# Splitting the attention score phase into two single-bank steps and retuning the chain latencies

A Trainium2 kernel in Tile, reviewed for correctness before it was run.

## The reference

~~~python
import jax, jax.numpy as jnp
from jax import lax
import numpy as np
D_MODEL = 1024
BATCH = 1
SEQ = 2048
DEPTH = 1
CONV_WIDTH = D_MODEL
CONV_KERNEL = 31
HEAD_DIM = 64
N_Q_HEADS = 16
N_KV_HEADS = 4
GROUP = N_Q_HEADS // N_KV_HEADS
ATTN_WIDTH = N_Q_HEADS * HEAD_DIM
KV_WIDTH = N_KV_HEADS * HEAD_DIM
WINDOW = 128
BLOCK = 128
ROPE_THETA = 10000.0
RMS_EPS = 1e-5
LN_EPS = 1e-5
N_BRANCHES = 2
SECTION_WIDTHS = (
    2 * CONV_WIDTH,
    CONV_WIDTH,
    ATTN_WIDTH,
    KV_WIDTH,
    KV_WIDTH,
    ATTN_WIDTH,
    N_BRANCHES * D_MODEL,
)
SPLIT_POINTS = tuple(int(v) for v in np.cumsum(SECTION_WIDTHS)[:-1])
IN_WIDTH = sum(SECTION_WIDTHS)
kernel_name = "hybrid_conformer_conv_swa_sink_gated_block"
def rmsnorm(x, g):
    xf = x.astype(jnp.float32)
    y = xf * lax.rsqrt(jnp.mean(xf * xf, axis=-1, keepdims=True) + RMS_EPS)
    return (y * g.astype(jnp.float32)).astype(x.dtype)
def layernorm(x, g, b):
    xf = x.astype(jnp.float32)
    mu = jnp.mean(xf, axis=-1, keepdims=True)
    var = jnp.mean(jnp.square(xf - mu), axis=-1, keepdims=True)
    y = (xf - mu) * lax.rsqrt(var + LN_EPS)
    return (y * g.astype(jnp.float32) + b.astype(jnp.float32)).astype(x.dtype)
def rope(t, pos):
    inv_freq = ROPE_THETA ** (-jnp.arange(0, HEAD_DIM, 2, dtype=jnp.float32) / HEAD_DIM)
    ang = pos.astype(jnp.float32)[:, None] * inv_freq[None, :]
    cos = jnp.cos(ang)[None, :, None, :]
    sin = jnp.sin(ang)[None, :, None, :]
    tf = t.astype(jnp.float32)
    t1, t2 = jnp.split(tf, 2, axis=-1)
    out = jnp.concatenate([t1 * cos - t2 * sin, t2 * cos + t1 * sin], axis=-1)
    return out.astype(t.dtype)
def conformer_conv(glu_in, w_dw, b_dw, ln_g, ln_b):
    a, b = jnp.split(glu_in, 2, axis=-1)
    h = a * jax.nn.sigmoid(b)
    h = lax.conv_general_dilated(
        h, w_dw[:, None, :].astype(h.dtype), window_strides=(1,),
        padding=[(CONV_KERNEL - 1, 0)],
        dimension_numbers=("NWC", "WIO", "NWC"),
        feature_group_count=CONV_WIDTH) + b_dw
    h = layernorm(h, ln_g, ln_b)
    return jax.nn.silu(h)
def sliding_window_attention(q, k, v, sinks):
    B, S = q.shape[0], q.shape[1]
    nb = S // BLOCK
    qb = q.reshape(B, nb, BLOCK, N_KV_HEADS, GROUP, HEAD_DIM)
    def band(t):
        tb = t.reshape(B, nb, BLOCK, N_KV_HEADS, HEAD_DIM)
        prev = jnp.pad(tb, ((0, 0), (1, 0), (0, 0), (0, 0), (0, 0)))[:, :-1]
        return jnp.concatenate([prev, tb], axis=2)
    kb, vb = band(k), band(v)
    scores = jnp.einsum("bnqhgd,bnkhd->bnhgqk", qb, kb).astype(jnp.float32) * (HEAD_DIM ** -0.5)
    qi = jnp.arange(BLOCK)[:, None]
    kj = jnp.arange(2 * BLOCK)[None, :]
    rel = qi + BLOCK - kj
    in_window = (rel >= 0) & (rel < WINDOW)
    key_pos = jnp.arange(nb)[:, None, None] * BLOCK - BLOCK + kj[None]
    mask = in_window[None] & (key_pos >= 0)
    scores = jnp.where(mask[None, :, None, None], scores, jnp.float32(-1e30))
    sink = sinks.astype(jnp.float32).reshape(N_KV_HEADS, GROUP)[None, None, :, :, None, None]
    m = jnp.maximum(jnp.max(scores, axis=-1, keepdims=True), sink)
    p = jnp.exp(scores - m)
    denom = jnp.sum(p, axis=-1, keepdims=True) + jnp.exp(sink - m)
    probs = (p / denom).astype(v.dtype)
    out = jnp.einsum("bnhgqk,bnkhd->bnqhgd", probs, vb)
    return out.reshape(B, S, ATTN_WIDTH)
def setup_inputs(seed: int = 0) -> dict:
    key = jax.random.key(seed)
    ks = jax.random.split(key, 13)
    f32 = jnp.float32
    x = jax.random.normal(ks[0], (BATCH, SEQ, D_MODEL), f32)
    norm_g = 1.0 + 0.02 * jax.random.normal(ks[1], (DEPTH, D_MODEL), f32)
    w_in = jax.random.normal(ks[2], (DEPTH, D_MODEL, IN_WIDTH), f32) * D_MODEL ** -0.5
    conv_dw_w = jax.random.normal(ks[3], (DEPTH, CONV_KERNEL, CONV_WIDTH), f32) * CONV_KERNEL ** -0.5
    conv_dw_b = 0.02 * jax.random.normal(ks[4], (DEPTH, CONV_WIDTH), f32)
    conv_ln_g = 1.0 + 0.02 * jax.random.normal(ks[5], (DEPTH, CONV_WIDTH), f32)
    conv_ln_b = 0.02 * jax.random.normal(ks[6], (DEPTH, CONV_WIDTH), f32)
    w_conv_out = jax.random.normal(ks[7], (DEPTH, CONV_WIDTH, D_MODEL), f32) * CONV_WIDTH ** -0.5
    attn_sinks = 0.5 * jax.random.normal(ks[8], (DEPTH, N_Q_HEADS), f32)
    w_attn_out = jax.random.normal(ks[9], (DEPTH, ATTN_WIDTH, D_MODEL), f32) * ATTN_WIDTH ** -0.5
    w_out = jax.random.normal(ks[10], (DEPTH, D_MODEL, D_MODEL), f32) * D_MODEL ** -0.5
    final_norm_g = 1.0 + 0.02 * jax.random.normal(ks[11], (D_MODEL,), f32)
    return {"x": x, "norm_g": norm_g, "w_in": w_in, "conv_dw_w": conv_dw_w,
            "conv_dw_b": conv_dw_b, "conv_ln_g": conv_ln_g, "conv_ln_b": conv_ln_b,
            "w_conv_out": w_conv_out, "attn_sinks": attn_sinks, "w_attn_out": w_attn_out,
            "w_out": w_out, "final_norm_g": final_norm_g}
def reference(x, norm_g, w_in, conv_dw_w, conv_dw_b, conv_ln_g, conv_ln_b,
              w_conv_out, attn_sinks, w_attn_out, w_out, final_norm_g):
    B, S = x.shape[0], x.shape[1]
    pos = jnp.arange(S, dtype=jnp.int32)
    for l in range(DEPTH):
        h = rmsnorm(x, norm_g[l])
        proj = jnp.einsum("bsd,de->bse", h, w_in[l])
        glu_in, conv_gate, q, k, v, attn_gate, merge_logits = jnp.split(proj, SPLIT_POINTS, axis=-1)
        c = conformer_conv(glu_in, conv_dw_w[l], conv_dw_b[l], conv_ln_g[l], conv_ln_b[l])
        y_conv = jnp.einsum("bsc,cd->bsd", c * jax.nn.silu(conv_gate), w_conv_out[l])
        q = rope(q.reshape(B, S, N_Q_HEADS, HEAD_DIM), pos)
        k = rope(k.reshape(B, S, N_KV_HEADS, HEAD_DIM), pos)
        v = v.reshape(B, S, N_KV_HEADS, HEAD_DIM)
        a = sliding_window_attention(q, k, v, attn_sinks[l])
        y_attn = jnp.einsum("bsa,ad->bsd", a * jax.nn.silu(attn_gate), w_attn_out[l])
        gates = jax.nn.sigmoid(merge_logits)
        g_conv, g_attn = jnp.split(gates, 2, axis=-1)
        merged = g_conv * y_conv + g_attn * y_attn
        x = x + jnp.einsum("bsd,de->bse", merged, w_out[l])
    return rmsnorm(x, final_norm_g)
_drawn_inputs = setup_inputs
def setup_inputs(seed=0):
    import zlib
    import numpy as np
    out = dict(_drawn_inputs(seed))
    spreads = {}
    factors = {'norm_g': 8.0,
     'conv_dw_b': 25.215,
     'conv_ln_g': 108.55,
     'conv_ln_b': 106.38,
     'attn_sinks': 200.0,
     'final_norm_g': 22.616}
    for name, (base, spread) in spreads.items():
        noise = np.random.default_rng([zlib.crc32(name.encode()), seed]).standard_normal(out[name].shape)
        drawn = base * np.exp(spread * noise) if base else spread * noise
        out[name] = __import__('jax').numpy.asarray(drawn.astype(out[name].dtype))
    for name, factor in factors.items():
        out[name] = (out[name] * factor).astype(out[name].dtype)
    return out
~~~

## The kernel before

This version passed the check below.

~~~python
from collections import deque
from contextlib import ExitStack
from itertools import cycle
import numpy as np
import concourse.bass as bass
import concourse.tile as tile
from concourse import mybir
from concourse._compat import with_exitstack
from concourse.masks import make_identity
F32 = mybir.dt.float32
F32R = mybir.dt.float32r
I32 = mybir.dt.int32
AF = mybir.ActivationFunctionType
ALU = mybir.AluOpType
AX = mybir.AxisListType
P = 128
S = 2048
D = 1024
KC = D // P
T = 1024
NSWEEP = S // T
NB = T // P
TH = 512
TAPS = 31
HALO = TAPS - 1
HD = 64
NH = 16
NKV = 4
GQ = NH // NKV
C_GLU_A, C_GLU_B, C_CGATE, C_Q, C_K, C_V, C_AGATE, C_MC, C_MA = (
    0, 1024, 2048, 3072, 4096, 4352, 4608, 5632, 6656)
HH = HD // 2
E_Q, E_K = 3072 // P, 4096 // P
NR = TAPS + 4
EPS = 1e-5
NEG = -1e30
MM_US = 0.2275
LN_LAT = (14.0, 24.0)
LN_EVERY = 1.6
GLU_AFTER = (0, 6, 12, 16, 19, 22, 25, 28)
ROPE_EVERY = 3.2
CONV_EVERY = 2.4
ATT_EVERY = 13.8
LAT = (22.0, 16.0)
PRIO = 60
SCALE = HD ** -0.5
@with_exitstack
def hybrid_block(ctx: ExitStack, tc: tile.TileContext, x, par_d, w_in, w_conv, sinks, w_attn, w_out,
                 fin_g, rope_t, out):
    nc = tc.nc
    pe, act, dve, pool = nc.tensor, nc.scalar, nc.vector, nc.gpsimd
    const = ctx.enter_context(tc.tile_pool(name="const", bufs=1))
    slots = ctx.enter_context(tc.tile_pool(name="slots", bufs=1))
    stage = ctx.enter_context(tc.tile_pool(name="stage", bufs=4))
    work = ctx.enter_context(tc.tile_pool(name="work", bufs=2))
    mm_ps = ctx.enter_context(tc.tile_pool(name="mm_ps", bufs=4, space=bass.MemoryType.PSUM))
    tp_ps = ctx.enter_context(tc.tile_pool(name="tp_ps", bufs=2, space=bass.MemoryType.PSUM))
    cv_ps = ctx.enter_context(tc.tile_pool(name="cv_ps", bufs=1, space=bass.MemoryType.PSUM))
    dram = ctx.enter_context(tc.tile_pool(name="dram", bufs=1, space=bass.MemoryType.DRAM))
    x2, out2 = x[0], out[0]
    wout = w_out[0].rearrange("(k p) e -> p k e", p=P)
    def f(ap):
        return ap.bitcast(F32)
    H = [f"h{i}" for i in range(16)]
    A = [f"a{i}" for i in range(16)]
    C = [f"c{i}" for i in range(8)]
    WIDE = set(C) | {"a14"}
    def slot(tag, shape, dt, name):
        n = int(np.prod(shape[1:]))
        full = HALO + T + 2 if tag in WIDE else 1024
        t = slots.tile([P, full], dt, tag=tag, name=name)
        v = t[:, 0:n]
        if len(shape) == 3:
            v = v.rearrange("p (a b) -> p a b", b=shape[2])
        elif len(shape) == 4:
            v = v.rearrange("p (a b c) -> p a b c", b=shape[2], c=shape[3])
        return v
    def t2k(name, dt=F32):
        return work.tile([P, TH], dt, tag="t2k", name=name, bufs=5)
    rot = {}
    def next_of(key, tags):
        rot.setdefault(key, cycle(range(len(tags))))
        return tags[next(rot[key])]
    def load_first(half):
        xs = []
        for j in range(4):
            r0 = (4 * half + j) * P
            xs.append(slot(A[7 * half + j], [P, D], F32, f"xf{half}_{j}"))
            nc.sync.dma_start(out=xs[-1], in_=x2[r0:r0 + P, :])
        return xs
    x_first = load_first(0)
    ident_r = const.tile([P, P], F32R, name="ident_r")
    ident = f(ident_r)
    ident_0 = slot(A[4], [P, P], F32, "ident_0")
    make_identity(nc, ident_0)
    dve.tensor_copy(out=ident_r, in_=ident_0)
    ones_0 = slot(A[5], [P, P], F32, "ones_0")
    dve.memset(ones_0, 1.0 / D)
    ones = const.tile([P, P], F32R, name="ones")
    dve.tensor_copy(out=ones, in_=ones_0)
    causal = const.tile([P, P], F32, name="causal")
    dve.memset(causal, 1.0)
    pool.affine_select(out=causal, in_=causal, pattern=[[-1, P]], compare_op=ALU.is_ge, fill=0.0,
                       base=0, channel_multiplier=1)
    causal_i = causal.bitcast(I32).unsqueeze(1).broadcast_to([P, 2, P])
    eps = const.tile([P, 2], F32, name="eps_t")
    dve.memset(eps, EPS)
    act.activation(out=eps[:, 1:2], in_=eps[:, 0:1], func=AF.Sqrt)
    eps = eps[:, 0:1]
    sink_bc = const.tile([P, NH], F32, name="sink_bc")
    nsink = const.tile([P, NH], F32, name="nsink")
    nc.sync.dma_start(out=sink_bc, in_=sinks.partition_broadcast(P).rearrange("p o h -> p (o h)"))
    dve.tensor_scalar(out=nsink, in0=sink_bc, scalar1=-1.0, scalar2=None, op0=ALU.mult)
    par = const.tile([P, KC, NR], F32, name="par")
    nc.sync.dma_start(out=par, in_=par_d)
    def tap(c, j):
        return par[:, c, j:j + 1]
    g_norm = par[:, :, TAPS:TAPS + 1]
    def cbias(c):
        return par[:, c, TAPS + 1:TAPS + 2]
    def lng(c):
        return par[:, c, TAPS + 2:TAPS + 3]
    def lnb(c):
        return par[:, c, TAPS + 3:TAPS + 4]
    glu_halo = const.tile([P, KC, HALO], F32, name="glu_halo")
    dve.memset(glu_halo, 0.0)
    spill = {n: dram.tile([NSWEEP * KC, P, T], F32, name=f"d_{n}")
             for n in ("ag", "cg", "ma", "mc")}
    d_q = dram.tile([2, 2, P, S // P, GQ, P], F32, name="d_q")
    d_k = dram.tile([2, 2, P, S], F32, name="d_k")
    d_a = dram.tile([NSWEEP * KC, P, 2, T], F32, name="d_a")
    d_v = dram.tile([2, 2, S // P, P, 2, 2 * HD], F32, name="d_v")
    v_last = const.tile([P, 2, P], F32, name="v_last")
    dve.memset(v_last, 0.0)
    class Line:
        t = 0.0
        late = []
        bg = deque()
        soon = deque()
        bg_t = 0.0
        every = 2.0
        def spend(self, us):
            self.t += us
            if self.soon:
                self.soon.popleft()()
            while True:
                if self.bg and self.bg_t <= self.t:
                    self.bg.popleft()()
                    self.bg_t += self.every
                    continue
                if not self.bg:
                    self.bg_t = max(self.bg_t, self.t)
                due = sorted((c for c in self.late if c[0] <= self.t), key=lambda c: c[0])
                for c in due:
                    if c[2]():
                        self.late.remove(c)
                        self.step(c[1], c[2])
                        break
                else:
                    return
        def step(self, chain, ok):
            with tc.high_priority(offset=2 * PRIO):
                got = next(chain, None)
            if got is not None:
                self.t += got[0]
                self.late.append((self.t + got[1], chain, ok))
        def start(self, chain, ok=lambda: True):
            self.step(chain, ok)
        def after(self, us, chain, ok):
            self.late.append((self.t + us, chain, ok))
        def finish_bg(self):
            while self.bg:
                self.bg.popleft()()
        def finish(self):
            self.finish_bg()
            while self.late:
                self.t = max(self.t, min(c[0] for c in self.late))
                self.spend(0.1)
        def run(self, items):
            held = None
            for item in items:
                item[0]()
                if held is not None:
                    for us in held[1]():
                        self.spend(us)
                held = item
            for us in held[1]():
                self.spend(us)
            self.finish()
    line = Line()
    n_w = 84
    d_lo = dram.tile([n_w, 2, P, 4, P], F32, name="d_lo")
    lo_at, lo_stored = {}, set()
    def split_lo(out_, full, hi, eng):
        eng.tensor_tensor(out=out_, in0=full, in1=f(hi), op=ALU.subtract)
    def load_w(src, name):
        parts = []
        at = lo_at.setdefault((src.tensor.name, src.offset), len(lo_at))
        for kh in range(2):
            raw = stage.tile([P, 4, P], F32, tag="raw", name=f"raw_{name}{kh}")
            nc.sync.dma_start(out=raw, in_=src[:, 4 * kh:4 * kh + 4, :])
            hi = stage.tile([P, 4, P], F32R, tag="whi", name=f"whi_{name}{kh}")
            lo = stage.tile([P, 4, P], F32R, tag="wlo", name=f"wlo_{name}{kh}")
            act.copy(hi, raw)
            if (at, kh) in lo_stored:
                nc.sync.dma_start(out=f(lo), in_=d_lo[at, kh])
            else:
                split_lo(lo, raw, hi, pool)
            parts.append((hi, lo))
        def keep(kh):
            if (at, kh) not in lo_stored:
                lo_stored.add((at, kh))
                nc.sync.dma_start(out=d_lo[at, kh], in_=f(parts[kh][1]))
        return lambda k: (parts[k // 4][0][:, k % 4, :], parts[k // 4][1][:, k % 4, :]), keep
    def project(src, rhs, name, evac, halves=(0, 1)):
        got = {}
        def prefetch():
            got["w"] = load_w(src, name)
        def blocks():
            for half in halves:
                ps = mm_ps.tile([P, TH], F32, tag="mm", name=f"mm_{name}{half}")
                for k in range(KC):
                    whi, wlo = got["w"][0](k)
                    r = rhs(k, half)
                    for i, (a, b) in enumerate(((whi, r[:, 0, :]), (whi, r[:, 1, :]), (wlo, r[:, 0, :]))):
                        pe.matmul(out=ps, lhsT=a, rhs=b, start=(k == 0 and i == 0),
                                  stop=(k == KC - 1 and i == 2))
                    if k == KC - 1:
                        with tc.high_priority(offset=PRIO):
                            evac(half, ps)
                    if half == halves[-1] and k % 4 == 3:
                        got["w"][1](k // 4)
                    yield 3 * MM_US
        def by_halves():
            return [project(src, rhs, f"{name}{h}", evac, (h,)) for h in range(2)]
        return prefetch, blocks, by_halves
    def put_split(dst, src32, lo_eng):
        act.copy(dst[:, 0, :], src32)
        split_lo(dst[:, 1, :], src32, dst[:, 0, :], lo_eng)
    def make_tiles(tags, half, name):
        return [slot(tags[half * 8 + k], [P, 2, TH], F32R, f"{name}{half}_{k}") for k in range(KC)]
    raw_tags = cycle(("raw", "whi", "wlo"))
    def raw_tile(name):
        return stage.tile([P, TH], F32, tag=next(raw_tags), name=name)
    def build_h(s, b, tiles):
        r0 = s * T + b * P
        xt, ss = [], work.tile([P, 2], F32, tag="ss", name=f"ss{s}_{b}")
        for i in range(2):
            xh = raw_tile(f"x{s}_{b}_{i}")
            nc.sync.dma_start(out=xh, in_=x2[r0:r0 + P, i * TH:(i + 1) * TH])
            act.activation(out=t2k(f"sq{s}_{b}_{i}"), in_=xh, func=AF.Square,
                           accum_out=ss[:, i:i + 1])
            xt.append(xh)
        rs = work.tile([P, 2], F32, tag="rs", name=f"rs{s}_{b}")
        dve.tensor_tensor(out=rs[:, 0:1], in0=ss[:, 0:1], in1=ss[:, 1:2], op=ALU.add)
        act.activation(out=rs[:, 1:2], in_=rs[:, 0:1], func=AF.Sqrt, bias=eps, scale=1.0 / D)
        dve.reciprocal(out=rs[:, 0:1], in_=rs[:, 1:2])
        for i in range(2):
            dve.tensor_scalar(out=xt[i], in0=xt[i], scalar1=rs[:, 0:1], scalar2=None, op0=ALU.mult)
        yield 0.0, 8.0
        for i in range(2):
            tp = tp_ps.tile([P, 4, P], F32, tag="tp", name=f"tpx{s}_{b}_{i}")
            for j in range(4):
                pe.transpose(out=tp[:, j, :], in_=xt[i][:, j * P:(j + 1) * P], identity=ident)
            hs = t2k(f"hs{s}_{b}_{i}").rearrange("p (a b) -> p a b", b=P)
            dve.tensor_tensor(out=hs, in0=tp, in1=g_norm[:, 4 * i:4 * i + 4, :].broadcast_to([P, 4, P]),
                              op=ALU.mult)
            c0 = (b % 4) * P
            for j in range(4):
                dst = tiles[4 * i + j]
                act.copy(dst[:, 0, c0:c0 + P], hs[:, j, :])
                split_lo(dst[:, 1, c0:c0 + P], hs[:, j, :], dst[:, 0, c0:c0 + P], dve)
            yield 0.44, (1.0 if i == 0 else 0.0)
    h_tags = [H, H[8:16] + A[0:8]]
    a_tags = [A, H[0:8] + A[8:16]]
    ht = [make_tiles(h_tags[0], 0, "hT0_"), None]
    def build_h_first(half, xs):
        ss = work.tile([P, 2, 4], F32, tag="ss0", name=f"ssf{half}")
        for j in range(4):
            xt = xs[j]
            sq = slot(C[j], [P, D], F32, f"sqf{half}_{j}")
            act.activation(out=sq, in_=xt, func=AF.Square, accum_out=ss[:, 0, j:j + 1])
            act.activation(out=ss[:, 1, j:j + 1], in_=ss[:, 0, j:j + 1], func=AF.Sqrt, bias=eps,
                           scale=1.0 / D)
            dve.reciprocal(out=ss[:, 0, j:j + 1], in_=ss[:, 1, j:j + 1])
            dve.tensor_scalar(out=xt, in0=xt, scalar1=ss[:, 0, j:j + 1], scalar2=None, op0=ALU.mult)
        yield 0.0, 6.0
        if half == 1:
            ht[1] = make_tiles(h_tags[0], 1, "hT0_")
        for k in range(KC):
            tp = tp_ps.tile([P, 4, P], F32, tag="tp", name=f"tpf{half}_{k}")
            for j in range(4):
                pe.transpose(out=tp[:, j, :], in_=xs[j][:, k * P:(k + 1) * P], identity=ident)
            d = ht[half][k].rearrange("p a (j t) -> p a j t", t=P)
            act.activation(out=d[:, 0], in_=tp, func=AF.Copy, scale=g_norm[:, k, :])
            dve.scalar_tensor_tensor(out=d[:, 1], in0=tp, scalar=g_norm[:, k, :], in1=f(d[:, 0]),
                                     op0=ALU.mult, op1=ALU.subtract)
            yield 0.44, 0.8
    def program():
        for s in range(NSWEEP):
            yield from sweep(s)
    def sweep(s):
        AT, HT = a_tags[s], h_tags[s]
        hT = ht if s == 0 else list(ht)
        def h_rhs(k, half):
            return hT[half][k]
        glu_slot = [C[7], C[6], AT[14], C[7], C[6], AT[14], C[7], AT[14]]
        glu, cv, acc, conv_done = {}, {}, {}, []
        csum = work.tile([P, T], F32, tag="ln0", name=f"csum{s}", bufs=1)
        def conv_ops(c):
            ops = []
            def first():
                acc[c] = cv_ps.tile([P, T], F32, tag="acc", name=f"acc{s}_{c}")
                dve.tensor_scalar(out=acc[c], in0=glu[c][:, 0:T], scalar1=tap(c, 0), scalar2=cbias(c),
                                  op0=ALU.mult, op1=ALU.add)
            def nxt(j):
                to = acc[c]
                if j == TAPS - 1:
                    to = cv[c] = slot(C[c], [P, T], F32, f"cv{s}_{c}")
                dve.scalar_tensor_tensor(out=to, in0=glu[c][:, j:j + T], scalar=tap(c, j),
                                         in1=acc[c], op0=ALU.mult, op1=ALU.add)
                if j == TAPS - 1:
                    if not conv_done:
                        pool.tensor_copy(out=csum, in_=cv[c])
                    else:
                        pool.tensor_tensor(out=csum, in0=csum, in1=cv[c], op=ALU.add)
                    conv_done.append(c)
                    if len(conv_done) == KC:
                        line.start(ln_chain())
            ops.append(first)
            for j in range(1, TAPS):
                ops.append(lambda j=j: nxt(j))
            return ops
        def glu_items(c):
            def ev_b(half, ps):
                if half == 0:
                    glu[c] = slot(glu_slot[c], [P, HALO + T], F32, f"glu{s}_{c}")
                    pool.tensor_copy(out=glu[c][:, 0:HALO], in_=glu_halo[:, c, :])
                o = HALO + half * TH
                act.activation(out=glu[c][:, o:o + TH], in_=ps, func=AF.Sigmoid)
            def ev_a(half, ps):
                g = glu[c][:, HALO + half * TH:HALO + (half + 1) * TH]
                dve.tensor_tensor(out=g, in0=ps, in1=g, op=ALU.mult)
                if half == 1:
                    if s + 1 < NSWEEP:
                        pool.tensor_copy(out=glu_halo[:, c, :], in_=glu[c][:, T:T + HALO])
                    line.bg.extend(conv_ops(c))
            return [project(w_in[C_GLU_B // P + c], h_rhs, f"gb{s}_{c}", ev_b),
                    project(w_in[C_GLU_A // P + c], h_rhs, f"ga{s}_{c}", ev_a)]
        stored = set()
        def gate_item(kind, col, func, e):
            def ev(half, ps):
                g = t2k(f"{kind}{s}_{e}_{half}")
                act.activation(out=g, in_=ps, func=func if kind == "ag" else AF.Copy)
                nc.sync.dma_start(out=spill[kind][s * KC + e, :, half * TH:(half + 1) * TH], in_=g)
                if half == 1:
                    stored.add((kind, e))
            return project(w_in[col // P + e], h_rhs, f"{kind}{s}_{e}", ev)
        def load_gate(kind, e, half):
            g = t2k(f"l{kind}{s}_{e}_{half}")
            nc.sync.dma_start(out=g, in_=spill[kind][s * KC + e, :, half * TH:(half + 1) * TH])
            act.activation(out=g, in_=g, func=AF.Silu if kind == "cg" else AF.Sigmoid)
            return g
        cs = {}
        def load_rope():
            for half in range(2):
                cs[half] = slot(AT[11 + half], [P, 2, TH], F32, f"cs{s}_{half}")
                t0 = s * T + half * TH
                nc.sync.dma_start(out=cs[half], in_=rope_t[:, :, t0:t0 + TH])
        def rope_items(name, e, store):
            first = {}
            def ev_a(half, ps):
                t = first[half] = slot(AT[4 + half], [P, 2, TH], F32, f"ra{s}_{name}_{half}")
                dve.tensor_tensor(out=t[:, 0, :], in0=ps, in1=cs[half][:, 0, :], op=ALU.mult)
                dve.tensor_tensor(out=t[:, 1, :], in0=ps, in1=cs[half][:, 1, :], op=ALU.mult)
            def ev_b(half, ps):
                a = first[half]
                b = slot(next_of("rb", [AT[6], AT[13]]), [P, 2, TH], F32, f"rb{s}_{name}_{half}")
                dve.tensor_tensor(out=b[:, 1, :], in0=ps, in1=cs[half][:, 1, :], op=ALU.mult)
                dve.tensor_tensor(out=b[:, 0, :], in0=ps, in1=cs[half][:, 0, :], op=ALU.mult)
                pool.tensor_tensor(out=a[:, 0, :], in0=a[:, 0, :], in1=b[:, 1, :], op=ALU.subtract)
                pool.tensor_tensor(out=a[:, 1, :], in0=a[:, 1, :], in1=b[:, 0, :], op=ALU.add)
                for i in range(2):
                    hl = slot(next_of("hl", AT[7:11]), [P, 2, TH], F32R, f"hl{s}_{name}_{half}_{i}")
                    put_split(hl, a[:, i, :], dve)
                    store(i, half, f(hl))
            return [project(w_in[e], h_rhs, f"{name}a{s}", ev_a),
                    project(w_in[e + 1], h_rhs, f"{name}b{s}", ev_b)]
        def store_k(i, half, hl):
            t0 = s * T + half * TH
            nc.sync.dma_start(out=d_k[:, i, :, t0:t0 + TH].rearrange("a p t -> p a t"), in_=hl)
        def store_q(r):
            def store(i, half, hl):
                b0 = s * NB + 4 * half
                for a in range(2):
                    nc.sync.dma_start(out=d_q[a, i, :, b0:b0 + 4, r, :],
                                      in_=hl[:, a, :].rearrange("p (b t) -> p b t", t=P))
            return store
        def v_item(i):
            def chain(half, vs):
                yield 0.0, 7.0
                tp = tp_ps.tile([P, 4, P], F32, tag="tp", name=f"tpv{s}_{i}_{half}")
                for j in range(4):
                    pe.transpose(out=tp[:, j, :], in_=vs[:, j * P:(j + 1) * P], identity=ident)
                vf, d = (t2k(f"{n}{s}_{i}_{half}").rearrange("p (b c) -> p b c", c=P) for n in ("vf", "vd"))
                act.copy(vf, tp)
                dve.tensor_tensor(out=d[:, 1:4], in0=tp[:, 1:4], in1=vf[:, 0:3], op=ALU.subtract)
                dve.tensor_tensor(out=d[:, 0], in0=tp[:, 0], in1=v_last[:, i], op=ALU.subtract)
                act.copy(v_last[:, i], vf[:, 3])
                b0 = s * NB + 4 * half
                for n, full in enumerate((tp, d)):
                    to = slot(next_of("hl", AT[7:11]), [P, 4, 2, 2 * HD], F32R, f"v{'td'[n]}{s}_{i}_{half}")
                    part = full.rearrange("p b (g d) -> p b g d", d=HD)
                    act.copy(to[:, :, :, 0:HD], part)
                    split_lo(to[:, :, :, HD:], part, to[:, :, :, 0:HD], dve)
                    nc.sync.dma_start(out=d_v[n, i, b0:b0 + 4].rearrange("b p g d -> p b g d"), in_=f(to))
                yield 0.44, 0.0
            def ev(half, ps):
                vs = t2k(f"vs{s}_{i}_{half}")
                act.copy(vs, ps)
                line.start(chain(half, vs))
            return project(w_in[C_V // P + i], h_rhs, f"v{i}{s}", ev)
        vg = {}
        def load_v(n):
            if n >= NKV * NB:
                return
            g, b = divmod(n, NB)
            blk = s * NB + b
            t = vg[n // 4] = slot(AT[15], [P, 2, 4, 2 * HD], F32R, f"vg{s}_{n}")
            j0 = 1 if blk == 0 else 0
            nc.sync.dma_start(out=f(t[:, 0, j0:]),
                              in_=d_v[0, g // 2, blk - 1 + j0:blk + 3, :, g % 2].rearrange("b p d -> p b d"))
            nc.sync.dma_start(out=f(t[:, 1]),
                              in_=d_v[1, g // 2, blk:blk + 4, :, g % 2].rearrange("b p d -> p b d"))
        done, qk = {}, {}
        def load_qk(n):
            if n >= NKV * NB:
                return
            g, b = divmod(n, NB)
            blk = s * NB + b
            t = slot(next_of("qk", AT[11:13]), [P, 2, 4 * P], F32R, f"qk{s}_{n}")
            q, k = t[:, 0, :].rearrange("p (r t) -> p r t", t=P), t[:, 1, :].rearrange("p (a t) -> p a t", a=2)
            qk[n] = (q, k)
            fs = slice(g * HH, (g + 1) * HH)
            for i in range(4):
                nc.sync.dma_start(out=f(q[i * HH:(i + 1) * HH]), in_=d_q[i // 2, i % 2, fs, blk, :, :])
            k0 = max(blk - 1, 0) * P
            nk = (blk + 1) * P - k0
            for i in range(4):
                nc.sync.dma_start(out=f(k[i * HH:(i + 1) * HH, :, 2 * P - nk:]),
                                  in_=d_k[:, i % 2, fs, k0:k0 + nk].rearrange("a p t -> p a t"))
        begun = set()
        def attention(n):
            g, b = divmod(n, NB)
            begun.add(n)
            u = f"{s}_{g}_{b}"
            blk = s * NB + b
            first = blk == 0
            q, k = qk.pop(n)
            load_qk(n + 1)
            scs = []
            for h in range(GQ):
                if h % 2 == 0:
                    scs.append(tp_ps.tile([P, 2, 2, P], F32, tag="tp", name=f"sc{u}_{h // 2}"))
                sc = scs[-1][:, h % 2]
                for j in range(2):
                    if first:
                        o, r = sc[:, 1, :], k[:, j, P:]
                    else:
                        o, r = sc, k[:, j]
                    pe.matmul(out=o, lhsT=q[:, h, :], rhs=r, start=(j == 0), stop=(j == 1))
            ss = slot(next_of("ss", AT[4:7] + AT[13:14]), [P, 1024], F32, f"ss{u}")
            sb = ss[:, 0:512].rearrange("p (h q) -> p h q", q=P)
            oT, ga = (ss[:, c:c + 256].rearrange("p (a q) -> p a q", q=P) for c in (512, 768))
            if first:
                pool.memset(sb, NEG)
            for i, sc in enumerate(scs):
                part = sb[:, 2 * i:2 * i + 2, :]
                if not first:
                    act.copy(part, sc[:, :, 0, :])
                dve.copy_predicated(out=part, mask=causal_i, data=sc[:, :, 1, :])
            st = work.tile([P, 6, GQ], F32, tag="st", name=f"st{u}", bufs=4)
            mx, ngm, es, den, rinv, dlt = (st[:, i, :] for i in range(6))
            hd = slice(g * GQ, (g + 1) * GQ)
            dve.tensor_reduce(out=mx, in_=sb, axis=AX.X, op=ALU.max, negate=True)
            dve.scalar_tensor_tensor(out=ngm, in0=mx, scalar=SCALE, in1=nsink[:, hd], op0=ALU.mult,
                                     op1=ALU.min)
            dve.tensor_tensor(out=dlt, in0=sink_bc[:, hd], in1=ngm, op=ALU.add)
            act.activation(out=es, in_=dlt, func=AF.Exp)
            for h in range(GQ):
                act.activation(out=sb[:, h, :], in_=sb[:, h, :], func=AF.Exp, scale=SCALE,
                               bias=ngm[:, h:h + 1], accum_out=den[:, h:h + 1])
            dve.tensor_tensor(out=den, in0=den, in1=es, op=ALU.add)
            dve.reciprocal(out=rinv, in_=den)
            for h in range(GQ):
                act.activation(out=sb[:, h, :], in_=sb[:, h, :], func=AF.Copy, scale=rinv[:, h:h + 1])
            yield 0.96, LAT[0]
            tpp = tp_ps.tile([P, GQ, P], F32, tag="tp", name=f"tpp{u}")
            for h in range(GQ):
                pe.transpose(out=tpp[:, h, :], in_=sb[:, h, :], identity=ident)
            e2 = slice(s * KC + 2 * g, s * KC + 2 * g + 2)
            qs = slice(b * P, (b + 1) * P)
            nc.sync.dma_start(out=ga, in_=spill["ag"][e2, :, qs].rearrange("c p q -> p c q"))
            pt = slot(next_of("pt", AT[7:9]), [P, 2, GQ, P], F32R, f"pt{u}")
            act.copy(pt[:, 0], tpp)
            split_lo(pt[:, 1], tpp, pt[:, 0], dve)
            if first:
                seq = [(0, 1, pt)]
            else:
                pc = slot(next_of("pc", AT[9:11]), [P, 2, GQ, P], F32R, f"pc{u}")
                pool.affine_select(out=pc, in_=f(pt), pattern=[[0, 2], [0, GQ], [1, P]],
                                   compare_op=ALU.is_ge, fill=0.0, base=0, channel_multiplier=-1)
                seq = [(0, b % 4, pt), (1, b % 4, pc)]
            yield 0.44, LAT[1]
            ov = tp_ps.tile([P, GQ, P], F32, tag="tp", name=f"ov{u}")
            nm = 2 * len(seq)
            for i in range(nm):
                w, j, pp = seq[i // 2]
                pe.matmul(out=ov, lhsT=vg[n // 4][:, w, j], rhs=pp[:, i % 2], start=(i == 0), stop=(i == nm - 1))
            if n % 4 == 3:
                load_v(n + 1)
            ovp = ov.rearrange("p (i r) q -> p i r q", r=2)
            for r, own, other in ((0, slice(0, HD), slice(HD, P)), (1, slice(HD, P), slice(0, HD))):
                act.copy(oT[own], ovp[other, :, r, :])
                dve.tensor_tensor(out=oT[own], in0=ovp[own, :, r, :], in1=oT[own], op=ALU.add)
            pool.tensor_tensor(out=oT, in0=oT, in1=ga, op=ALU.mult)
            hl = sb.rearrange("p (l c) q -> p l c q", c=2)
            act.copy(hl[:, 0].bitcast(F32R), oT)
            split_lo(hl[:, 1].bitcast(F32R), oT, hl[:, 0], pool)
            for i in range(2):
                nc.sync.dma_start(out=d_a[e2, :, i, qs].rearrange("c p q -> p c q"), in_=hl[:, i])
            done[n] = True
            yield nm * MM_US, 0.0
        def start_attention():
            load_qk(0)
            load_v(0)
            for n in range(NKV * NB):
                line.after(22.0 + n * ATT_EVERY, attention(n),
                           lambda n=n: n not in begun or ("ag", 2 * (n // NB) + 1) in stored)
            line.every = CONV_EVERY
            start_tail()
        ln = {}
        def ln_parts(src, name):
            parts = []
            for half in range(2):
                full = src[:, half * TH:(half + 1) * TH]
                hi, lo = (t2k(f"{name}{p}{s}_{half}", F32R) for p in "hl")
                act.copy(hi, full)
                split_lo(lo, full, hi, dve)
                parts.append((hi, lo))
            return parts
        def ln_stats(parts, name):
            st = []
            for half in range(2):
                st.append(tp_ps.tile([P, TH], F32, tag="tp", name=f"{name}{s}_{half}"))
                for i in range(2):
                    pe.matmul(out=st[half], lhsT=ones, rhs=parts[half][i], start=(i == 0), stop=(i == 1))
            return st
        def ln_center(c):
            dve.tensor_tensor(out=cv[c], in0=cv[c], in1=ln["mu"], op=ALU.subtract)
            if c == 0:
                ln["v"] = work.tile([P, T], F32, tag="ln0", name=f"vsum{s}", bufs=1)
            for half in range(2):
                hs = slice(half * TH, (half + 1) * TH)
                if c == 0:
                    act.activation(out=ln["v"][:, hs], in_=cv[c][:, hs], func=AF.Square)
                else:
                    q = t2k(f"sq{s}_{c}_{half}")
                    act.activation(out=q, in_=cv[c][:, hs], func=AF.Square)
                    dve.tensor_tensor(out=ln["v"][:, hs], in0=ln["v"][:, hs], in1=q, op=ALU.add)
        def ln_recip(i):
            r = ln["r"][:, i * (T // 4):(i + 1) * (T // 4)]
            dve.reciprocal(out=r, in_=r)
        def ln_apply(c):
            dve.tensor_tensor(out=cv[c], in0=cv[c], in1=ln["r"], op=ALU.mult)
            act.activation(out=cv[c], in_=cv[c], func=AF.Silu, scale=lng(c), bias=lnb(c))
        def ln_chain():
            parts = ln_parts(csum, "csum")
            yield 0.0, LN_LAT[0]
            st = ln_stats(parts, "lnmu")
            ln["mu"] = slot(AT[14], [P, T], F32, f"mu{s}")
            for half in range(2):
                act.copy(ln["mu"][:, half * TH:(half + 1) * TH], st[half])
            line.every = LN_EVERY
            line.bg.extend([lambda c=c: ln_center(c) for c in range(KC)])
            line.bg.append(lambda: line.start(ln_chain2()))
            yield 4 * MM_US, 0.0
        def ln_chain2():
            parts = ln_parts(ln["v"], "vsum")
            yield 0.0, LN_LAT[1]
            st = ln_stats(parts, "lnvar")
            ln["r"] = work.tile([P, T], F32, tag="ln0", name=f"rstd{s}", bufs=1)
            for half in range(2):
                act.activation(out=ln["r"][:, half * TH:(half + 1) * TH], in_=st[half], func=AF.Sqrt, bias=eps)
            work_ops = [lambda i=i: ln_recip(i) for i in range(4)]
            line.bg.extend(work_ops + [lambda c=c: ln_apply(c) for c in range(KC)])
            line.late.append((line.t, u_chain(), lambda: len(uT) > 0))
            yield 4 * MM_US, 0.0
        aT, uT = [[None] * KC, [None] * KC], []
        def gated(dst, kind, e, half, other):
            g = load_gate(kind, e, half)
            dve.tensor_tensor(out=g, in0=g, in1=other(), op=ALU.mult)
            put_split(dst, g, dve)
        def a_op(e, h):
            aT[h][e] = slot(AT[8 * h + e], [P, 2, TH], F32R, f"aT{s}_{h}_{e}")
            nc.sync.dma_start(out=f(aT[h][e]), in_=d_a[s * KC + e, :, :, h * TH:(h + 1) * TH])
        a_ops = [lambda e=e, h=h: a_op(e, h) for h in range(2) for e in range(KC)]
        def u_op(e, h):
            gated(uT[h][e], "cg", e, h, lambda: cv[e][:, h * TH:(h + 1) * TH])
            stored.add(("u", e, h))
        def u_chain():
            for e in range(KC):
                line.bg.extend([lambda e=e, h=h: u_op(e, h) for h in range(2)])
            return
            yield
        def a_chain():
            for op in a_ops:
                op()
                yield 0.0, 1.5
        def start_tail():
            line.late.append((line.t, a_chain(), lambda: NKV * NB - 1 in done))
        def start_u():
            uT.extend(make_tiles(HT, h, f"uT{s}_") for h in range(2))
        gates = [gate_item("ag", C_AGATE, AF.Silu, e) for e in range(KC)]
        gates += [gate_item("cg", C_CGATE, AF.Silu, e) for e in range(KC)]
        gates += [gate_item("ma", C_MA, AF.Sigmoid, e) for e in range(KC)]
        gates += [gate_item("mc", C_MC, AF.Sigmoid, e) for e in range(KC)]
        line.every = ROPE_EVERY
        def ahead(item, work):
            def blocks():
                work()
                yield from item[1]()
            return item[0], blocks
        others = rope_items("k", E_K, store_k) + [v_item(i) for i in range(2)]
        for r in range(GQ):
            others += rope_items(f"q{r}_", E_Q + 2 * r, store_q(r))
        nqkv = len(others)
        others += gates
        glu_after = list(GLU_AFTER)
        load_rope()
        if s == 0:
            halves = [item[2]() for item in glu_items(0) + others[:1]]
            halves[0][0][0]()
            xs = load_first(1)
            for _ in build_h_first(0, x_first):
                pass
            line.start(build_h_first(1, xs))
            for half in range(2):
                for i, item in enumerate(halves):
                    yield ((lambda: None) if half == i == 0 else item[half][0],) + item[half][1:]
            glu_after.pop(0)
        for i, item in enumerate(others):
            todo = [item] if s or i else []
            if glu_after and i == glu_after[0]:
                glu_after.pop(0)
                todo = glu_items(KC - 1 - len(glu_after)) + todo
            if i == nqkv:
                todo[0] = ahead(todo[0], start_attention)
            yield from todo
        mp = {}
        def ya_item(e, first):
            def ev(half, ps):
                if half == 0:
                    if ("u", e, 1) not in stored:
                        line.finish()
                    mp[e] = slot(C[e], [P, T], F32, f"mp{s}_{e}")
                g = load_gate("ma", e, half)
                dve.tensor_tensor(out=mp[e][:, half * TH:(half + 1) * TH], in0=ps, in1=g, op=ALU.mult)
            prefetch, blocks, _ = project(w_attn[e], lambda k, half: aT[half][k],
                                       f"ya{s}_{e}", ev)
            if not first:
                return prefetch, blocks
            def first_blocks():
                start_u()
                if None in aT[0] + aT[1]:
                    line.finish()
                yield from blocks()
            return prefetch, first_blocks
        mT = []
        def yc_item(e):
            def ev(half, ps):
                if not mT:
                    mT.extend(make_tiles(AT, h, f"mT{s}_") for h in range(2))
                g = load_gate("mc", e, half)
                dve.tensor_tensor(out=g, in0=ps, in1=g, op=ALU.mult)
                pool.tensor_tensor(out=g, in0=g, in1=mp[e][:, half * TH:(half + 1) * TH], op=ALU.add)
                put_split(mT[half][e], g, dve)
            return project(w_conv[e], lambda k, half: uT[half][k], f"yc{s}_{e}", ev)
        yield ya_item(0, True)
        for e in range(1, KC):
            yield ya_item(e, False)
        for e in range(KC):
            yield yc_item(e)
        gb = work.tile([P, D], F32, tag="ln0", name=f"gb{s}", bufs=1)
        nc.sync.dma_start(out=gb, in_=fin_g.partition_broadcast(P))
        y, yss = {}, {}
        nxt_h = s + 1 < NSWEEP
        if nxt_h:
            ht[:] = [make_tiles(h_tags[s + 1], 0, f"hT{s + 1}_"), None]
        wo = {}
        def load_wo(n, k):
            raw = raw_tile(f"rawo{s}_{n}_{k}")
            nc.sync.dma_start(out=raw, in_=wout[:, k, n * TH:(n + 1) * TH])
            w = slot(C[k], [P, 2, TH], F32R, f"wo{s}_{n}_{k}")
            act.copy(w[:, 0, :], raw)
            split_lo(w[:, 1, :], raw, w[:, 0, :], dve)
            wo[(n, k)] = w
        def finish_block(n, b, ps):
            r0 = s * T + b * P
            ns = slice(n * TH, (n + 1) * TH)
            dve.tensor_tensor(out=y[b][:, ns], in0=ps, in1=y[b][:, ns], op=ALU.add)
            act.activation(out=t2k(f"ysq{s}_{n}_{b}"), in_=y[b][:, ns], func=AF.Square,
                           accum_out=yss[b][:, n:n + 1])
            if n == 0:
                return
            rs = work.tile([P, 2], F32, tag="rs", name=f"yrs{s}_{b}")
            dve.tensor_tensor(out=rs[:, 0:1], in0=yss[b][:, 0:1], in1=yss[b][:, 1:2], op=ALU.add)
            act.activation(out=rs[:, 1:2], in_=rs[:, 0:1], func=AF.Sqrt, bias=eps, scale=1.0 / D)
            dve.reciprocal(out=rs[:, 0:1], in_=rs[:, 1:2])
            parts = 2 if s == NSWEEP - 1 and b == NB - 1 else 1
            for i in range(parts):
                cols = slice(i * D // parts, (i + 1) * D // parts)
                dve.scalar_tensor_tensor(out=y[b][:, cols], in0=y[b][:, cols], scalar=rs[:, 0:1],
                                         in1=gb[:, cols], op0=ALU.mult, op1=ALU.mult)
                nc.sync.dma_start(out=out2[r0:r0 + P, cols], in_=y[b][:, cols])
        def out_item(n, b):
            r0 = s * T + b * P
            def prefetch():
                if n == 0:
                    y[b] = slot(HT[b], [P, T], F32, f"y{s}_{b}")
                    nc.sync.dma_start(out=y[b], in_=x2[r0:r0 + P, :])
                    yss[b] = work.tile([P, 2], F32, tag="yss", name=f"yss{s}_{b}", bufs=NB)
            def blocks():
                ps = mm_ps.tile([P, TH], F32, tag="mm", name=f"o{s}_{n}_{b}")
                c0 = (b % 4) * P
                for k in range(KC):
                    m, w = mT[b // 4][k], wo[(n, k)]
                    for i, (a, r) in enumerate(((m[:, 0], w[:, 0]), (m[:, 0], w[:, 1]), (m[:, 1], w[:, 0]))):
                        pe.matmul(out=ps, lhsT=a[:, c0:c0 + P], rhs=r, start=(k == 0 and i == 0),
                                  stop=(k == KC - 1 and i == 2))
                    if n == 0 and b == NB - 1:
                        load_wo(1, k)
                    if k == KC - 1:
                        finish_block(n, b, ps)
                    yield 3 * MM_US
                if nxt_h:
                    if n == 0 and b % 2 == 1:
                        line.start(build_h(s + 1, b // 2, ht[0]))
                    if n == 1 and 3 <= b < 7:
                        if b == 3:
                            ht[1] = make_tiles(h_tags[s + 1], 1, f"hT{s + 1}_")
                        line.start(build_h(s + 1, b + 1, ht[1]))
            return prefetch, blocks
        line.soon.extend([lambda k=k: load_wo(0, k) for k in range(KC)])
        for n in range(2):
            for b in range(NB):
                yield out_item(n, b)
    line.run(program())
def tiles_of(w, cols):
    return np.ascontiguousarray(w[:, cols].reshape(KC, P, -1, P).transpose(2, 1, 0, 3))
def columns():
    cols = np.arange(7680)
    half = np.arange(HH)
    q = [C_Q + (g * GQ + r) * HD + i * HH + half for r in range(GQ) for i in range(2) for g in range(NKV)]
    k = [C_K + g * HD + i * HH + half for i in range(2) for g in range(NKV)]
    cols[C_Q:C_K], cols[C_K:C_V] = np.concatenate(q), np.concatenate(k)
    return cols
def rope_tables():
    inv = (10000.0 ** (-np.arange(0, HD, 2, dtype=np.float32) / np.float32(HD)).astype(np.float64))
    inv = inv.astype(np.float32)
    ang = (np.arange(S, dtype=np.float32)[:, None] * inv[None, :]).astype(np.float32)
    c = np.cos(ang.astype(np.float64)).astype(np.float32)
    n = np.sin(ang.astype(np.float64)).astype(np.float32)
    return np.ascontiguousarray(np.tile(np.stack([c.T, n.T], 1), (NKV, 1, 1)))
def kernel(**inputs):
    import concourse.bacc as _bacc
    from concourse.bass_utils import run_bass_kernel_spmd as _run
    nc = _bacc.Bacc("TRN2", target_bir_lowering=False, num_devices=1,
                     dynamic_dma_scratch_size=2048)
    a = {n: np.asarray(v) for n, v in inputs.items()}
    rows = np.concatenate([a["conv_dw_w"][0], a["norm_g"], a["conv_dw_b"], a["conv_ln_g"], a["conv_ln_b"]])
    allc = np.arange(D)
    given = [
        ("x", a["x"]),
        ("par", rows.reshape(NR, KC, P).transpose(2, 1, 0)),
        ("w_in", tiles_of(a["w_in"][0], columns())),
        ("w_conv_out", tiles_of(a["w_conv_out"][0], allc)),
        ("attn_sinks", a["attn_sinks"]),
        ("w_attn_out", tiles_of(a["w_attn_out"][0], allc)),
        ("w_out", a["w_out"]),
        ("final_norm_g", a["final_norm_g"]),
        ("rope", rope_tables()),
    ]
    arrays, args = {}, []
    for name, a in given:
        a = np.ascontiguousarray(a)
        arrays[f"in_{name}_dram"] = a
        args.append(nc.dram_tensor(f"in_{name}_dram", a.shape, F32, kind="ExternalInput").ap())
    args.append(nc.dram_tensor("out_0_dram", (1, S, D), F32, kind="ExternalOutput").ap())
    with tile.TileContext(nc) as tc:
        with tc.manual_schedule(engines={nc.tensor.engine}):
            hybrid_block(tc, *args)
    r = _run(nc, [arrays], core_ids=[0])
    return r.results[0]["out_0_dram"]
~~~

## The change

The change makes each attention block's score phase take one "tp" PSUM bank at a time instead of both. `attention(n)` now computes two heads' scores, moves them to SBUF, yields for about 3 us of other tensor work, then does the other two heads and the softmax. The later waits are rebalanced through `LAT = (3.0, 17.5, 16.5)`, so a block takes about as long as before. `begun.add(n)` moves to the second step, so that the wait for the spilled gates still guards only the step that reads them.

~~~diff
--- before.py
+++ after.py
@@ -40,9 +40,9 @@
 GLU_AFTER = (0, 6, 12, 16, 19, 22, 25, 28)
 ROPE_EVERY = 3.2
 CONV_EVERY = 2.4
 ATT_EVERY = 13.8
-LAT = (22.0, 16.0)
+LAT = (3.0, 17.5, 16.5)
 PRIO = 60
 SCALE = HD ** -0.5
 @with_exitstack
 def hybrid_block(ctx: ExitStack, tc: tile.TileContext, x, par_d, w_in, w_conv, sinks, w_attn, w_out,
@@ -451,35 +451,34 @@
                                   in_=d_k[:, i % 2, fs, k0:k0 + nk].rearrange("a p t -> p a t"))
         begun = set()
         def attention(n):
             g, b = divmod(n, NB)
-            begun.add(n)
             u = f"{s}_{g}_{b}"
             blk = s * NB + b
             first = blk == 0
             q, k = qk.pop(n)
             load_qk(n + 1)
-            scs = []
-            for h in range(GQ):
-                if h % 2 == 0:
-                    scs.append(tp_ps.tile([P, 2, 2, P], F32, tag="tp", name=f"sc{u}_{h // 2}"))
-                sc = scs[-1][:, h % 2]
-                for j in range(2):
-                    if first:
-                        o, r = sc[:, 1, :], k[:, j, P:]
-                    else:
-                        o, r = sc, k[:, j]
-                    pe.matmul(out=o, lhsT=q[:, h, :], rhs=r, start=(j == 0), stop=(j == 1))
             ss = slot(next_of("ss", AT[4:7] + AT[13:14]), [P, 1024], F32, f"ss{u}")
             sb = ss[:, 0:512].rearrange("p (h q) -> p h q", q=P)
             oT, ga = (ss[:, c:c + 256].rearrange("p (a q) -> p a q", q=P) for c in (512, 768))
             if first:
                 pool.memset(sb, NEG)
-            for i, sc in enumerate(scs):
+            for i in range(2):
+                sc = tp_ps.tile([P, 2, 2, P], F32, tag="tp", name=f"sc{u}_{i}")
+                for h in range(2):
+                    for j in range(2):
+                        if first:
+                            o, r = sc[:, h, 1, :], k[:, j, P:]
+                        else:
+                            o, r = sc[:, h], k[:, j]
+                        pe.matmul(out=o, lhsT=q[:, 2 * i + h, :], rhs=r, start=(j == 0), stop=(j == 1))
                 part = sb[:, 2 * i:2 * i + 2, :]
                 if not first:
                     act.copy(part, sc[:, :, 0, :])
                 dve.copy_predicated(out=part, mask=causal_i, data=sc[:, :, 1, :])
+                if i == 0:
+                    yield 0.48, LAT[0]
+            begun.add(n)
             st = work.tile([P, 6, GQ], F32, tag="st", name=f"st{u}", bufs=4)
             mx, ngm, es, den, rinv, dlt = (st[:, i, :] for i in range(6))
             hd = slice(g * GQ, (g + 1) * GQ)
             dve.tensor_reduce(out=mx, in_=sb, axis=AX.X, op=ALU.max, negate=True)
@@ -493,9 +492,9 @@
             dve.tensor_tensor(out=den, in0=den, in1=es, op=ALU.add)
             dve.reciprocal(out=rinv, in_=den)
             for h in range(GQ):
                 act.activation(out=sb[:, h, :], in_=sb[:, h, :], func=AF.Copy, scale=rinv[:, h:h + 1])
-            yield 0.96, LAT[0]
+            yield 0.48, LAT[1]
             tpp = tp_ps.tile([P, GQ, P], F32, tag="tp", name=f"tpp{u}")
             for h in range(GQ):
                 pe.transpose(out=tpp[:, h, :], in_=sb[:, h, :], identity=ident)
             e2 = slice(s * KC + 2 * g, s * KC + 2 * g + 2)
@@ -510,9 +509,9 @@
                 pc = slot(next_of("pc", AT[9:11]), [P, 2, GQ, P], F32R, f"pc{u}")
                 pool.affine_select(out=pc, in_=f(pt), pattern=[[0, 2], [0, GQ], [1, P]],
                                    compare_op=ALU.is_ge, fill=0.0, base=0, channel_multiplier=-1)
                 seq = [(0, b % 4, pt), (1, b % 4, pc)]
-            yield 0.44, LAT[1]
+            yield 0.44, LAT[2]
             ov = tp_ps.tile([P, GQ, P], F32, tag="tp", name=f"ov{u}")
             nm = 2 * len(seq)
             for i in range(nm):
                 w, j, pp = seq[i // 2]
~~~

## The check

The check is the build for the chip, then a run in the instruction-level simulator with its race detector on. The run must end, and the outputs must be finite and agree with the reference within bounds. The ways it can end:

A. it passes
B. a data race: two accesses to the same memory (SBUF, PSUM or DRAM) that nothing orders, a PSUM bank conflict among them
C. a semaphore race: a wait that different increments can meet, or an increment or clear that is not ordered with a wait and can change what the wait sees
D. deadlock or hang: instructions wait on each other for ever, whether the build finds the cycle, the simulator stops, or the run times out
E. NaN or inf turns up in an output or on the way
F. wrong values: finite, but they differ from the reference by more than the check allows
G. a read of memory that was never written or still holds another tile's data, or an access out of bounds
H. the build refuses the kernel: no space, an operand or instruction that the hardware rules do not allow, or a check of the builder such as low-precision accumulation
I. the chip stops the program with an error

## The review, before the run

Only `attention(n)` and `LAT` change. PE order follows the code (`manual_schedule(engines={nc.tensor.engine})`). A new fault would therefore come from a PE instruction waiting on a later PE instruction, from a tile read too late, or from the gate condition.

**Gate condition.** The `ok` lambda is `n not in begun or ("ag", ...) in stored`. Steps 1 and 2 run while `n` is not in `begun`. Step 2 adds it, so step 3, which loads `ga` from `spill["ag"]`, is still guarded. For n=0 in the first sweep, step 3 falls due about 44 us after `start_attention`. `("ag", 1)` is stored 64 blocks in, near 45.6 us. The chain is skipped until then and slips under 2 us. Later groups have far more margin: n=8 needs `("ag", 3)`, stored near 71 us, and reaches step 3 near 154 us. Safe.

**`qk` slots (new exposure).** `q` and `k` are now read in step 2 as well, after a yield. Two slots rotate (`AT[11:13]`). `load_qk(n + 2)`, issued in step 1 of n+1, takes block n's slot. Step 2 of n comes about 3.5 us after step 1, plus at most one spend (about 0.7 us). Step 1 of n+1 comes 13.8 us after. `spend` runs due chains in due order, and `finish` jumps only to the earliest due time, so the order holds with about 9 us to spare. This place deserves the least trust. Tile's release would still make the load wait for the PE reads.

**"tp" banks.** There are two buffers. `sc` for each half is written, copied and read by `copy_predicated` within one step, so no bank is held across the yield. For its bank, each PE write waits on readers of earlier tiles. This is looser than before, when both banks were taken at once. PSUM use stays at 4 + 2 + 2 = 8 banks.

**PSUM accumulation.** Each head runs `start=(j == 0)`, then `stop=(j == 1)`, before the next head's start clears the bank's bits. The first head's data stays, as the Trainium skill's PSUM page says, and nothing accumulates onto it later. Head index `2 * i + h` matches the old mapping.

**`ss` slots.** Four tags rotate. Block n finishes with `ss` near +38.4 us plus slop, and n+4 writes it at +55.2 us. The PE order has no cycle through the `act.copy` into `sb`.

**`pt`/`pc`.** Two tags each. Block n's step 4 follows its step 3 by about 17 us, and n+2's step 3 comes 27.6 us after n's. Safe.

**`vg`.** `load_v(n + 1)` still follows the group's last `ov` matmuls. Safe.

**Uninitialised reads.** With `first`, the memset covers all of `sb` before either half, and `sc[:, :, 0, :]` is not read. Otherwise each half is fully copied before its predicated copy. `tensor_reduce` runs after both halves. Safe.

**`st`.** It is allocated and used up within step 2, with four buffers. Safe.

**Interaction with the layer norm.** Its parts hold four of five `t2k` buffers until the PE statistics, so a phase shift could matter. PE time per block is unchanged: 0.48 + 0.48 = 0.96. In sweep 0 the convolution ends at line time about 660.7. The last attention step runs near 669.6 now and 670.9 before. Both versions reach the mean statistics at 675.25 and the variance parts at block 894. The later schedule is identical, and sweep 1 therefore starts from the same time.

**`AT[14]`.** `mu` is last read near 687.1. At that point `a_chain`, now about 1.4 us earlier, has issued only up to operation 8. Operation 14 is the one that reuses the slot. Safe.

**Numerics.** The operands and the order within each row are the same, so values should not change.

Chances: A 0.93, B 0.01, C 0.005, D 0.03, E 0.005, F 0.01, G 0.005, H 0.004, I 0.001.

Forecast: A

## The result

The version passed the check. It also gave the right result on a Trainium2 chip.

## An earlier try

An earlier version of this change deadlocked:

~~~text
DeadlockException: Deadlock detected!
Tile vg0_4_2683 (needed by I-2684, InstDMACopy from kernel.py::431) is waiting for a slot of tag 'a15' of pool 'slots' (bufs=1); all of that tag's slots are held by vg0_0_1725.
Tile glu0_6_4458 (needed by I-4459, InstTensorCopy from kernel.py::338) is waiting for a slot of tag 'c7' of pool 'slots' (bufs=1); all of that tag's slots are held by glu0_3_2389.
Tile qk0_6_2558 (needed by I-2559, InstDMACopy from kernel.py::446) is waiting for a slot of tag 'a11' of pool 'slots' (bufs=1); all of that tag's slots are held by qk0_4_2267.
Tile ss0_0_4_2409 (needed by I-2656, InstDMACopy from kernel.py::502) is waiting for a slot of tag 'a4' of pool 'slots' (bufs=1); all of that tag's slots are held by ss0_0_0_1886.
Tile glu0_7_5123 (needed by I-5124, InstTensorCopy from kernel.py::338) is waiting for a slot of tag 'a14' of pool 'slots' (bufs=1); all of that tag's slots are held by glu0_5_3782.
Tile ss0_0_5_2567 (needed by I-2805, InstDMACopy from kernel.py::502) is waiting for a slot of tag 'a5' of pool 'slots' (bufs=1); all of that tag's slots are held by ss0_0_1_1989.
[cut]
~~~

From that version to this one:

~~~diff
--- before.py
+++ after.py
@@ -452,7 +452,6 @@
         begun = set()
         def attention(n):
             g, b = divmod(n, NB)
-            begun.add(n)
             u = f"{s}_{g}_{b}"
             blk = s * NB + b
             first = blk == 0
@@ -478,6 +477,7 @@
                 dve.copy_predicated(out=part, mask=causal_i, data=sc[:, :, 1, :])
                 if i == 0:
                     yield 0.48, LAT[0]
+            begun.add(n)
             st = work.tile([P, 6, GQ], F32, tag="st", name=f"st{u}", bufs=4)
             mx, ngm, es, den, rinv, dlt = (st[:, i, :] for i in range(6))
             hd = slice(g * GQ, (g + 1) * GQ)
~~~

## Which parts matter

Each of these was run through the same check:

- the change without its part at lines 44 to 44 (from `LAT = (22.0, 16.0)`) of the kernel before: was refused by the build ("IndexError: tuple index out of range /   line 185, in run: self.spend(us) /   line 157, in spend: self.step(c[1], c[2])")
- the change without its part at lines 461 to 471 (from `scs = []`) of the kernel before: passed the check

## Why

The PE order is the order of the code, because `manual_schedule(engines={nc.tensor.engine})` fixes it. That order comes from `Line`: a chain step is emitted once it is due and its `ok` condition holds. The change passed because splitting step 1 left the order of the older steps workable.

**The gate (the small slip).** The condition is `n not in begun or ("ag", 2 * (n // NB) + 1) in stored`. Only the step that loads `ga` needs it. `begun.add(n)` now stands after `yield 0.48, LAT[0]`, so steps 1 and 2 run freely and step 3 waits. The earlier try differs only in that line's place. With the add at the top of `attention(n)`, step 2 already waited for the gate, and the build found a deadlock.

**Counting sweep 0 from `start_attention`.** Before `("ag", 1)` is stored come 64 blocks of 0.6825 us (`gb`, `ga`, `ag` 0, `ag` 1), which is 43.7 us plus the chain steps already run.

- Earlier try: step 2 of block 0 was held until about 44.6. Its step 3 was then due at about 62.6 and its step 4 at about 79.6 or later. Step 3 of block 2 came near 71 to 74, and step 1 of block 4 came due at 77.2.
- This version: step 2 of block 0 runs near 26.4 and step 3 near 45.6. Step 4 is due near 62.5, ahead of both of those steps.

**Why that order deadlocked.** In code order, the holders `pt` and `ss` of block 0 come first. Then come step 3 of block 2, step 1 of block 4, and step 4 of block 0.

Step 3 of block 2 fills a "tp" bank. Its `act.copy(pt[:, 0], tpp)` needs `a7`, held by block 0's `pt` until block 0's `ov` matmuls have read it.

Step 1 of block 4 fills the other "tp" bank. Its `act.copy(part, sc[:, :, 0, :])` needs `a4`, held by `ss0_0_0` until block 0's store of `hl` in step 4.

Block 0's `ov`, later in PE order, then finds neither of the two banks free. Each side waits for the other.

The message shows the `ss` link: `ss0_0_4_2409` waits for a slot "held by ss0_0_0_1886". Its named waiter is the `ga` load rather than the copy. The `pt` and bank links are counted from the code; the printed lines are cut and do not show them. The waits on `vg0_0` and `qk0_4` fit as consequences: block 0's `ov` still has to read `vg0_0`, and step 2 of block 4 still has to read `qk0_4`.

**Other risky places.** `load_qk(n + 2)` reuses block n's slot from step 1 of n+1, about 13.8 us after step 1 of n. Step 2 of n is emitted about 3.5 us after that step. A step 2 of n emitted after step 1 of n+1 would make the load wait on Tile's release. One emitted after step 1 of n+2 would deadlock, because that step's matmuls need the load and come first in PE order.

Uninitialised reads: `pool.memset(sb, NEG)` covers both halves for the first block. `tensor_reduce` comes after the second half's `copy_predicated`.

**Parts left out.** Keeping `LAT` as two entries gives "IndexError: tuple index out of range", since the code reads `LAT[2]`. Keeping the old `scs` block beside the new loop computes scores into tiles that nothing reads, and it passed. Removing that block therefore saves work and is not needed to pass this check.

**Not settled.** No run shows how much the step times could move before the order breaks, or whether the change is faster: not run.

## On a chip

The result states that this version gave the right result on a Trainium2 chip, so the values are settled for that run. Neither pass says whether the split saves time, because the constants in `Line` only choose an instruction order at build; on timing, nothing is shown.

## The review in hindsight

The forecast was right. The deciding step was the gate paragraph: "Steps 1 and 2 run while `n` is not in `begun`", with step 3 of block 0 slipping under 2 us against a store near 45.6 us. The earlier try confirms that this was the line to check.

The review put the least trust elsewhere, in the `qk` slots. The deadlock of the earlier try ran through the gate's delay, the `ss` slots and, by counting, the `pt` slots and the two "tp" banks.

One argument is too strong: "so no bank is held across the yield". Emitting the copy in the same step does not free the bank. The copy can wait for an `ss` slot, as block 4's could in the earlier try, and the bank then stays full while later PE work is already emitted. The review's separate `ss` and `pt` counts close that hole for this version. The `pt` line used the nominal spacing of 17 against 27.6 us without adding block 0's gate delay, which is small here.

## What to carry to other kernels

When a step of a software pipeline is split by a new yield, recheck every condition that guards "the next step": a flag set before the new yield now guards a different one. Recount the first trips with the guard's delay included, and compare the step that frees each rotating slot with the step that takes it again. With one engine in fixed order and two PSUM banks, two tiles whose copies wait for slots can be enough to block the work that would free those slots, when that work comes later in the fixed order and needs a bank itself.
